# First feed-forward block: reset matmuls moved into the plain trips, with bank allocation ahead and half-width accumulation

A Trainium2 kernel in Tile, reviewed for correctness before it was run.

## The reference

~~~python
import math
import jax, jax.numpy as jnp
from jax import lax
import numpy as np
D_MODEL = 1024
BATCH = 1
SEQ = 512
DEPTH = 1
HEAD_DIM = 64
BLK = 128
RMS_EPS = 1e-6
NSA_HEADS = 8
NSA_KV_GROUPS = 2
NSA_CMP_LEN = 32
NSA_CMP_STRIDE = 16
NSA_CMP_HIDDEN = 256
NSA_SLC_LEN = 64
NSA_N_SEL = 16
NSA_WINDOW = 512
DIL_CONFIGS = ((128, 1), (512, 4), (2048, 16))
DIL_HEADS_PER_GROUP = 4
DIL_HEADS = DIL_HEADS_PER_GROUP * len(DIL_CONFIGS)
D_FF = ((8 * D_MODEL // 3 + 127) // 128) * 128
Q_NSA = NSA_HEADS * HEAD_DIM
KV_NSA = NSA_KV_GROUPS * HEAD_DIM
GATE_NSA = NSA_HEADS * 3
QKV_DIL = DIL_HEADS * HEAD_DIM
IN_DIM = Q_NSA + 6 * KV_NSA + GATE_NSA + 3 * QKV_DIL + 2 * D_MODEL
DIL_OUT = DIL_HEADS_PER_GROUP * HEAD_DIM
kernel_name = "hybrid_nsa_dilated_macaron_block"
def rms_norm(x, g):
    xf = x.astype(jnp.float32)
    y = xf * lax.rsqrt(jnp.mean(xf * xf, axis=-1, keepdims=True) + RMS_EPS)
    return (y * g.astype(jnp.float32)).astype(x.dtype)
def swiglu(x, w_gate, w_up, w_down):
    return (jax.nn.silu(x @ w_gate) * (x @ w_up)) @ w_down
def alibi_slopes(n):
    return jnp.asarray(2.0 ** (-8.0 * np.arange(1, n + 1) / n), dtype=jnp.float32)
def masked_softmax(s, mask):
    s = jnp.where(mask, s, -jnp.inf)
    m = jnp.max(s, axis=-1, keepdims=True)
    m = jnp.where(jnp.isfinite(m), m, 0.0)
    p = jnp.exp(s - m)
    den = jnp.maximum(jnp.sum(p, axis=-1, keepdims=True), 1e-30)
    return p / den, (m + jnp.log(den))[..., 0]
def banded_attention(q, k, v, n_prev, max_back, step, slopes):
    N, L, H, hd = q.shape
    G = k.shape[2]
    rep = H // G
    nb = L // BLK
    W = (n_prev + 1) * BLK
    qb = q.reshape(N, nb, BLK, G, rep, hd)
    def windows(t):
        tp = jnp.pad(t, ((0, 0), (n_prev * BLK, 0), (0, 0), (0, 0))).reshape(N, nb + n_prev, BLK, G, hd)
        return jnp.concatenate([tp[:, j:j + nb] for j in range(n_prev + 1)], axis=2)
    kw, vw = windows(k), windows(v)
    s = jnp.einsum('nbqgrd,nbkgd->nbgrqk', qb, kw, preferred_element_type=jnp.float32) * hd ** -0.5
    diff = (jnp.arange(BLK)[:, None] + n_prev * BLK) - jnp.arange(W)[None, :]
    key_abs = jnp.arange(nb)[:, None] * BLK - n_prev * BLK + jnp.arange(W)[None, :]
    s = s - slopes.reshape(G, rep)[:, :, None, None] * (diff * step).astype(jnp.float32)
    mask = ((diff >= 0) & (diff <= max_back))[None, None, None, None] & (key_abs >= 0)[None, :, None, None, None, :]
    p, lse = masked_softmax(s, mask)
    o = jnp.einsum('nbgrqk,nbkgd->nbqgrd', p.astype(v.dtype), vw).reshape(N, L, H, hd)
    lse = lse.transpose(0, 1, 4, 2, 3).reshape(N, L, H)
    return o, lse
def nsa_attention(q, k_cmp, v_cmp, k_slc, v_slc, k_win, v_win, gates,
                  pe_k, w_ck1, w_ck2, pe_v, w_cv1, w_cv2):
    B, S, H, hd = q.shape
    G = NSA_KV_GROUPS
    rep = H // G
    scale = hd ** -0.5
    slopes = alibi_slopes(H)
    sl_gr = slopes.reshape(G, rep)
    pos = jnp.arange(S)
    qg = q.reshape(B, S, G, rep, hd)
    n_cmp = (S - NSA_CMP_LEN) // NSA_CMP_STRIDE + 1
    blk_idx = jnp.arange(n_cmp)[:, None] * NSA_CMP_STRIDE + jnp.arange(NSA_CMP_LEN)[None, :]
    def compress(t, pe, w1, w2):
        tb = t[:, blk_idx] + pe[None, None, :, None, :]
        tb = tb.transpose(0, 1, 3, 2, 4).reshape(B, n_cmp, G, NSA_CMP_LEN * hd)
        return jax.nn.gelu(tb @ w1) @ w2
    kc = compress(k_cmp, pe_k, w_ck1, w_ck2)
    vc = compress(v_cmp, pe_v, w_cv1, w_cv2)
    cmp_end = jnp.arange(n_cmp) * NSA_CMP_STRIDE + NSA_CMP_LEN - 1
    dist_c = pos[:, None] - cmp_end[None, :]
    s_c = jnp.einsum('bsgrd,bcgd->bgrsc', qg, kc, preferred_element_type=jnp.float32) * scale
    s_c = s_c - sl_gr[:, :, None, None] * dist_c.astype(jnp.float32)
    p_cmp, _ = masked_softmax(s_c, dist_c >= 0)
    o_cmp = jnp.einsum('bgrsc,bcgd->bsgrd', p_cmp.astype(vc.dtype), vc).reshape(B, S, H, hd)
    n_slc = S // NSA_SLC_LEN
    c_start = jnp.arange(n_cmp) * NSA_CMP_STRIDE
    s_start = jnp.arange(n_slc) * NSA_SLC_LEN
    overlap = jnp.clip(jnp.minimum(c_start[:, None] + NSA_CMP_LEN, s_start[None, :] + NSA_SLC_LEN)
                       - jnp.maximum(c_start[:, None], s_start[None, :]), 0, None).astype(jnp.float32) / NSA_CMP_LEN
    imp = jnp.einsum('bgrsc,cj->bsgj', p_cmp, overlap)
    jb = jnp.arange(n_slc)[None, :]
    own = (pos // NSA_SLC_LEN)[:, None]
    forced = (jb == 0) | (jb == own) | (jb == own - 1)
    valid = jb * NSA_SLC_LEN <= pos[:, None]
    imp = jnp.where(forced[None, :, None, :], jnp.inf, jnp.where(valid[None, :, None, :], imp, -jnp.inf))
    n_sel = min(NSA_N_SEL, n_slc)
    _, sel = lax.top_k(imp, n_sel)
    kb = k_slc.reshape(B, n_slc, NSA_SLC_LEN, G, hd).transpose(0, 3, 1, 2, 4)
    vb = v_slc.reshape(B, n_slc, NSA_SLC_LEN, G, hd).transpose(0, 3, 1, 2, 4)
    nqb = S // BLK
    bi = jnp.arange(B)[:, None, None, None]
    gi = jnp.arange(G)[None, :, None, None]
    n_keys = n_sel * NSA_SLC_LEN
    def slc_block(args):
        qblk, selblk, qpos = args
        idx = selblk.transpose(0, 2, 1, 3)
        kg = kb[bi, gi, idx].reshape(B, G, BLK, n_keys, hd)
        vg = vb[bi, gi, idx].reshape(B, G, BLK, n_keys, hd)
        kpos = (idx[..., None] * NSA_SLC_LEN + jnp.arange(NSA_SLC_LEN)).reshape(B, G, BLK, n_keys)
        dist = qpos[None, None, :, None] - kpos
        s = jnp.einsum('bqgrd,bgqkd->bgrqk', qblk, kg, preferred_element_type=jnp.float32) * scale
        s = s - sl_gr[None, :, :, None, None] * dist[:, :, None].astype(jnp.float32)
        p, _ = masked_softmax(s, (dist >= 0)[:, :, None])
        return jnp.einsum('bgrqk,bgqkd->bqgrd', p.astype(vg.dtype), vg)
    xs = (qg.reshape(B, nqb, BLK, G, rep, hd).swapaxes(0, 1),
          sel.reshape(B, nqb, BLK, G, n_sel).swapaxes(0, 1),
          pos.reshape(nqb, BLK))
    o_slc = lax.map(slc_block, xs).swapaxes(0, 1).reshape(B, S, H, hd)
    o_win, _ = banded_attention(q, k_win, v_win, NSA_WINDOW // BLK, NSA_WINDOW - 1, 1, slopes)
    g = jax.nn.sigmoid(gates)
    return g[..., 0:1] * o_cmp + g[..., 1:2] * o_slc + g[..., 2:3] * o_win
def dilated_attention(q, k, v):
    B, S, _, hd = q.shape
    hpg = DIL_HEADS_PER_GROUP
    slopes = alibi_slopes(DIL_HEADS).reshape(len(DIL_CONFIGS), hpg)
    outs, lses = [], []
    for gidx, (window, dil) in enumerate(DIL_CONFIGS):
        Lp = -(-S // (dil * BLK)) * dil * BLK
        Ls = Lp // dil
        def strided(t):
            t = jnp.pad(t[:, :, gidx * hpg:(gidx + 1) * hpg], ((0, 0), (0, Lp - S), (0, 0), (0, 0)))
            return t.reshape(B, Ls, dil, hpg, hd).transpose(0, 2, 1, 3, 4).reshape(B * dil, Ls, hpg, hd)
        o, lse = banded_attention(strided(q), strided(k), strided(v), 1, window // dil, dil, slopes[gidx])
        outs.append(o.reshape(B, dil, Ls, hpg, hd).transpose(0, 2, 1, 3, 4).reshape(B, Lp, hpg, hd)[:, :S])
        lses.append(lse.reshape(B, dil, Ls, hpg).transpose(0, 2, 1, 3).reshape(B, Lp, hpg)[:, :S])
    w = jax.nn.softmax(jnp.stack(lses), axis=0)
    o = jnp.sum(w[..., None] * jnp.stack(outs).astype(jnp.float32), axis=0)
    return o.astype(q.dtype)
def token_mixer(h, w_in, pe_k, w_ck1, w_ck2, pe_v, w_cv1, w_cv2, w_nsa_o, w_dil_o, w_mix_out):
    B, S, _ = h.shape
    proj = h @ w_in
    sizes = [Q_NSA, 6 * KV_NSA, GATE_NSA, 3 * QKV_DIL, 2 * D_MODEL]
    q_n, kv_n, g_n, qkv_d, merge = jnp.split(proj, np.cumsum(sizes)[:-1].tolist(), axis=-1)
    q_n = q_n.reshape(B, S, NSA_HEADS, HEAD_DIM)
    kv_n = kv_n.reshape(B, S, 6, NSA_KV_GROUPS, HEAD_DIM)
    g_n = g_n.reshape(B, S, NSA_HEADS, 3)
    o_nsa = nsa_attention(q_n, kv_n[:, :, 0], kv_n[:, :, 1], kv_n[:, :, 2], kv_n[:, :, 3],
                          kv_n[:, :, 4], kv_n[:, :, 5], g_n, pe_k, w_ck1, w_ck2, pe_v, w_cv1, w_cv2)
    qkv_d = qkv_d.reshape(B, S, 3, DIL_HEADS, HEAD_DIM)
    o_dil = dilated_attention(qkv_d[:, :, 0], qkv_d[:, :, 1], qkv_d[:, :, 2])
    y_nsa = o_nsa.reshape(B, S, Q_NSA) @ w_nsa_o
    y_dil = o_dil.reshape(B, S, DIL_OUT) @ w_dil_o
    g_a, g_b = jnp.split(merge, 2, axis=-1)
    y = jax.nn.sigmoid(g_a) * y_nsa + jax.nn.sigmoid(g_b) * y_dil
    return y @ w_mix_out
def setup_inputs(seed: int = 0) -> dict:
    key = jax.random.key(seed)
    ks = iter(jax.random.split(key, 32))
    def w(shape, fan_in):
        return jax.random.normal(next(ks), (DEPTH,) + shape, jnp.float32) * fan_in ** -0.5
    def gain():
        return 1.0 + 0.01 * jax.random.normal(next(ks), (DEPTH, D_MODEL), jnp.float32)
    inp = {}
    inp["x"] = jax.random.normal(next(ks), (BATCH, SEQ, D_MODEL), jnp.float32)
    inp["ffn1_pre"] = gain()
    inp["ffn1_post"] = gain()
    inp["ffn1_w_gate"] = w((D_MODEL, D_FF), D_MODEL)
    inp["ffn1_w_up"] = w((D_MODEL, D_FF), D_MODEL)
    inp["ffn1_w_down"] = w((D_FF, D_MODEL), D_FF)
    inp["mix_pre"] = gain()
    inp["mix_post"] = gain()
    inp["w_in"] = w((D_MODEL, IN_DIM), D_MODEL)
    inp["nsa_pe_k"] = 0.1 * jax.random.normal(next(ks), (DEPTH, NSA_CMP_LEN, HEAD_DIM), jnp.float32)
    inp["nsa_w_ck1"] = w((NSA_CMP_LEN * HEAD_DIM, NSA_CMP_HIDDEN), NSA_CMP_LEN * HEAD_DIM)
    inp["nsa_w_ck2"] = w((NSA_CMP_HIDDEN, HEAD_DIM), NSA_CMP_HIDDEN)
    inp["nsa_pe_v"] = 0.1 * jax.random.normal(next(ks), (DEPTH, NSA_CMP_LEN, HEAD_DIM), jnp.float32)
    inp["nsa_w_cv1"] = w((NSA_CMP_LEN * HEAD_DIM, NSA_CMP_HIDDEN), NSA_CMP_LEN * HEAD_DIM)
    inp["nsa_w_cv2"] = w((NSA_CMP_HIDDEN, HEAD_DIM), NSA_CMP_HIDDEN)
    inp["w_nsa_o"] = w((Q_NSA, D_MODEL), Q_NSA)
    inp["w_dil_o"] = w((DIL_OUT, D_MODEL), DIL_OUT)
    inp["w_mix_out"] = w((D_MODEL, D_MODEL), D_MODEL)
    inp["ffn2_pre"] = gain()
    inp["ffn2_post"] = gain()
    inp["ffn2_w_gate"] = w((D_MODEL, D_FF), D_MODEL)
    inp["ffn2_w_up"] = w((D_MODEL, D_FF), D_MODEL)
    inp["ffn2_w_down"] = w((D_FF, D_MODEL), D_FF)
    return inp
def reference(x, ffn1_pre, ffn1_post, ffn1_w_gate, ffn1_w_up, ffn1_w_down,
              mix_pre, mix_post, w_in, nsa_pe_k, nsa_w_ck1, nsa_w_ck2,
              nsa_pe_v, nsa_w_cv1, nsa_w_cv2, w_nsa_o, w_dil_o, w_mix_out,
              ffn2_pre, ffn2_post, ffn2_w_gate, ffn2_w_up, ffn2_w_down):
    for l in range(DEPTH):
        h = rms_norm(x, ffn1_pre[l])
        x = x + 0.5 * rms_norm(swiglu(h, ffn1_w_gate[l], ffn1_w_up[l], ffn1_w_down[l]), ffn1_post[l])
        h = rms_norm(x, mix_pre[l])
        y = token_mixer(h, w_in[l], nsa_pe_k[l], nsa_w_ck1[l], nsa_w_ck2[l], nsa_pe_v[l],
                        nsa_w_cv1[l], nsa_w_cv2[l], w_nsa_o[l], w_dil_o[l], w_mix_out[l])
        x = x + rms_norm(y, mix_post[l])
        h = rms_norm(x, ffn2_pre[l])
        x = x + 0.5 * rms_norm(swiglu(h, ffn2_w_gate[l], ffn2_w_up[l], ffn2_w_down[l]), ffn2_post[l])
    return x
_drawn_inputs = setup_inputs
def setup_inputs(seed=0):
    import zlib
    import numpy as np
    out = dict(_drawn_inputs(seed))
    spreads = {}
    factors = {'ffn1_pre': 6.258,
     'ffn1_post': 8.0,
     'mix_pre': 5.249,
     'mix_post': 47.695,
     'nsa_pe_k': 8.0,
     'ffn2_pre': 64.0,
     'ffn2_post': 64.0,
     'nsa_pe_v': 8.0}
    for name, (base, spread) in spreads.items():
        noise = np.random.default_rng([zlib.crc32(name.encode()), seed]).standard_normal(out[name].shape)
        drawn = base * np.exp(spread * noise) if base else spread * noise
        out[name] = __import__('jax').numpy.asarray(drawn.astype(out[name].dtype))
    for name, factor in factors.items():
        out[name] = (out[name] * factor).astype(out[name].dtype)
    return out
~~~

## The kernel before

This version passed the check below.

Parts that the change does not touch are left out, as marked.

~~~python
from contextlib import ExitStack
import concourse.bass as bass
import concourse.tile as tile
from concourse import mybir
from concourse.masks import make_identity
F32 = mybir.dt.float32
F32R = mybir.dt.float32r
BF16 = mybir.dt.bfloat16
I32 = mybir.dt.int32
AF = mybir.ActivationFunctionType
OP = mybir.AluOpType
AX = mybir.AxisListType
PSUM = bass.MemoryType.PSUM
P = 128
D = 1024
S = 512
KT = D // P
NT = S // P
DFF = 2816
NF = DFF // P
MIX_TAIL = 8
BUSY = 19
RESET = 4
PLAIN = 2
AHEAD = 2
STAGED = 5
SHIFT = 48
KEEP = 4
X_TAGS = ("of", "of") + ("CB",) * 9
SUMS = [(p,) for p in range(11)] + [(11, 12)]
GATES_AHEAD = 4
LAG = 2
EPS = 1e-6
NCMP = 31
FILL = 1e36
FLOOR = 1e32
C_Q, C_KC, C_VC, C_KS, C_VS, C_KW, C_VW, C_G = 0, 512, 640, 768, 896, 1024, 1152, 1280
C_QD, C_KD, C_VD, C_GA = 1304, 2072, 2840, 3608
SLOTS = dict(x=8, Q=4, KA=4, KB=4, V=4, W=2, SP=11, PT=8, of=2, ring=3, CB=1, dm=1)
E_TAGS = ["Q"] * 4 + ["KA"] * 4 + ["KB"] * 4 + ["x"] * 8 + ["of"] * 2
LATER = 3
LATER_TAGS = ["KB"] * 4 + ["x"] * 4, ["KA"] * 2 + ["of"] * 2 + ["x"] * 4 + ["KB"] * 4 + ["x"] * 3 + ["SP"]
T_TAGS = ["SP"] * 11 + ["dm"]
SPLIT_TAGS = dict(X=["Q"] * 4 + ["KA"] * 2, O=["V"] * 4 + ["KA"] * 2 + ["KB"] * 4 + ["PT"] * 8 + ["W"] * 2 + ["CB", "ring"],
                  Y=["Q"] * 4 + ["KA"] * 2 + ["SP"] * 6)
HOLD_TAGS = ["SP"] * 8 + ["Q"] * 4
PS_BUFS = dict(S=3, T=2, V=1, F=2)
PS_TAGS = [t for t in PS_BUFS for _ in range(PS_BUFS[t])]
AFTER_FFN, AFTER_MIX = ("SS", "FF", "SS", "TT"), ("SS", "TT", "FF", "SV")
class Layer:
    def __init__(self, ctx, tc, a):
        self.tc, self.nc, self.a = tc, tc.nc, a
        self.pool = ctx.enter_context(tc.tile_pool(name="sb", bufs=1))
        self.psum = ctx.enter_context(tc.tile_pool(name="ps", bufs=1, space=PSUM))
# ... lines 55 to 74 left out
    def wide(self, dt=F32):
        return self.pool.tile([P, 2 * S], dt, name="CP_s", tag="CP", bufs=2)
    def slot(self, tag, dt=F32, shape=(P, S)):
        if tag == "CP":
            if not self.half:
                t = self.wide(dt)
                self.half = [t[:, S:]]
                return t[:, :S]
            return self.half.pop()
        return self.pool.tile(list(shape), dt, name=tag + "_s", tag=tag, bufs=SLOTS[tag])
    def sbt(self, tag, shape, dt=F32, bufs=1):
        return self.pool.tile(list(shape), dt, name=tag + "_t", tag=tag, bufs=bufs)
    def bank(self, tag=None):
# ... lines 88 to 90 left out
        return self.psum.tile([P, S], F32, name="pb_" + tag, tag="p" + tag, bufs=PS_BUFS[tag])
# ... lines 92 to 97 left out
    def raw(self, src, shape):
        r = self.pool.tile([P] + list(shape), F32, name="raw", tag="raw", bufs=3)
        self.nc.sync.dma_start(r, src)
        return r
    def wpair(self, shape):
        n = 1
        for s in shape:
            n *= s
        out = []
        for tag in ("whi", "wlo"):
            w = self.pool.tile([P, 1024], F32R, name=tag, tag=tag, bufs=3)[:, :n]
            if len(shape) == 2:
                w = w.rearrange("p (a b) -> p a b", b=shape[1])
            out.append(w)
        return out
    def split(self, dsthi, dstlo, src):
        self.last_cast = self.nc.scalar.copy(dsthi, src).ins
        self.last_sub = self.nc.vector.tensor_sub(dstlo, src, dsthi.bitcast(F32)).ins
    def wslots(self, src, tag):
        out = [], []
        for h in range(2):
            w = [self.slot(tag, F32R).rearrange("p (k f) -> p k f", k=4) for _ in range(2)]
            self.split(w[0], w[1], src[:, 4 * h:4 * h + 4])
            for o, v in zip(out, w):
                o.extend(v[:, k] for k in range(4))
        return out
    def ktiles(self, w):
        return [[v[:, k] for k in range(KT)] for v in w]
    def wsplit(self, src, shape):
        hi, lo = self.wpair(shape)
        self.split(hi, lo, src)
        return hi, lo
    def mm3(self, out, lhi, llo, rhi, rlo, start, stop, skip=False):
        mm = self.nc.tensor.matmul
        mm(out, lhi, rhi, start=start, stop=False, skip_group_check=skip)
        mm(out, lhi, rlo, start=False, stop=False, skip_group_check=skip)
        self.last_mm = mm(out, llo, rhi, start=False, stop=stop, skip_group_check=skip).ins
    def meansq(self, src, n, f=1.0, scale=None):
        junk = self.sbt("junk", [P, S], BF16)
        s = self.sbt("ss", [P, 1], bufs=8)
        self.nc.scalar.activation(junk[:, :n], src, AF.Square, scale=f * D ** -0.5 if scale is None else scale, accum_out=s)
        return s
    def rstd(self, parts, f=1.0):
        nc = self.nc
        eps = f * f * EPS
        v = self.sbt("rs", [P, 1], bufs=4)
        if len(parts) == 2:
            nc.vector.tensor_scalar(v, parts[0], parts[1], eps, op0=OP.add, op1=OP.add)
        else:
            nc.vector.tensor_scalar(v, parts[0], eps, None, op0=OP.add)
        r = self.sbt("rs2", [P, 1], bufs=4)
        nc.gpsimd.tensor_tensor(out=r, in0=v, in1=self.mhalf, op=OP.pow)
        return r
    def gains(self, vecs):
        out = []
        for v in vecs:
            gs = [self.slot("CP") for _ in range(2)] if v is not None else None
            for h in range(2 if gs else 0):
                self.nc.sync.dma_start(gs[h], v[h * S:(h + 1) * S].partition_broadcast(P))
            out.append(gs)
        return out
    def row_spread(self, v, tags):
# ... lines 160 to 163 left out
        for h in range(2):
            row = self.slot("SP")[0:1]
            nc.scalar.dma_start(row, v[h * S:(h + 1) * S].unsqueeze(0))
            b = self.bank(tags[h])
            nc.tensor.matmul(b, ones, row, start=True, stop=True)
            out.append(b)
        return out
    def new_xT(self, shift):
        self.xht, self.xlt = self.x_pair(shift)
        self.xh = [self.xht[:, k] for k in range(KT)]
        self.xl = [self.xlt[:, k] for k in range(KT)]
    def squares(self, t):
        return [self.meansq(x, S) for x in self.x[2 * t:2 * t + 2]]
    def norm_steps(self, t, pre, tags):
        nc = self.nc
        xn = self.sbt("tmp", [P, D], bufs=2)
        c = slice(t * P, (t + 1) * P)
        xh, xl = self.xht, self.xlt
        pt = {}
        def scale(h, r):
            hc = slice(h * S, (h + 1) * S)
            nc.vector.scalar_tensor_tensor(xn[:, hc], self.x[2 * t + h], r, pre[h], op0=OP.mult, op1=OP.mult)
        def transpose(h):
            pt[h] = self.bank(tags[h])
            for j in range(4):
                nc.tensor.transpose(pt[h][:, j * P:(j + 1) * P], xn[:, (4 * h + j) * P:(4 * h + j + 1) * P], self.ident)
        def cast(h):
            self.last_cast = nc.scalar.copy(xh[:, 4 * h:4 * h + 4, c], pt[h].rearrange("p (j c) -> p j c", j=4)).ins
        def rest(h):
            ks = slice(4 * h, 4 * h + 4)
            nc.vector.tensor_sub(xl[:, ks, c], pt[h].rearrange("p (j c) -> p j c", j=4), xh[:, ks, c].bitcast(F32))
        return scale, transpose, cast, rest
    def norm_T(self, t, pre, tags, sq=None):
# ... lines 197 to 206 left out
    def down(self, acts, wload, nk, tail, tags, post, finish):
# ... lines 208 to 211 left out
        for d in range(2):
            banks = [self.bank(tag) for tag in ("STFV", "STFS")[d]]
            held = []
            def mm(t, k, w):
                c = slice(t * P, (t + 1) * P)
                hi, lo = acts[k]
                self.mm3(banks[t], hi[:, c], lo[:, c], w[0], w[1], k == 0, k == nk - 1)
            for k0 in range(0, nk, 2):
                src = wload(d, k0)
                if d == 1 and k0 >= nk - tail:
                    for j in range(2):
                        w = [self.slot(tags.pop(0), F32R) for _ in range(2)]
# ... lines 224 to 230 left out
            if d == 0:
                gain = post()
                for t in range(NT):
                    ms0.append(self.meansq(banks[t], S))
                    nc.vector.tensor_mul(banks[t], banks[t], gain[0][0])
                    y0.append(banks[t])
                continue
            for t in range(NT):
                for k, w in held:
                    mm(t, k, w)
                if t in (1, 2) and self.pending:
                    self.pending.pop(0)()
                r = self.rstd([ms0[t], self.meansq(banks[t], S)])
                y1 = self.slot("ring")
                nc.vector.tensor_mul(y1, banks[t], gain[0][1])
                for x, y in ((self.x[2 * t], y0[t]), (self.x[2 * t + 1], y1)):
                    nc.vector.scalar_tensor_tensor(x, y, r, x, op0=OP.mult, op1=OP.add)
                finish(t, gain[1])
    def ring_of(self, gu, wd, td, tiles, loaded):
        NP = NF // 2
# ... lines 251 to 263 left out
    def refill(self, v):
        if self.order and not (len(self.order[0][0]) == 2 and any(v is u for u in self.spare)):
            key, src = self.order.pop(0)
            dst = v
            if len(key) == 2:
                dst = v[:, :src.shape[1] * S].rearrange("p (k d) -> p k d", d=S)
            self.last_refill = self.nc.sync.dma_start(dst, src).ins
            self.blocks_of[key] = v
    def raw_tile(self, shape):
        return self.pool.tile([P] + list(shape), F32, name="raw", tag="raw", bufs=3)
    def ffn(self, gu, wd, td, post, finish, xsrc, aside=None, opened=None):
        nc = self.nc
        NP = NF // 2
        later = LATER if opened else NP
        chains = {}
        def blk(p, h, f):
            return self.blocks_of[h, p, f]
        def view(w):
            return [w[:, n * S:(n + 1) * S].rearrange("p (k f) -> p k f", k=4) for n in range(2)]
        def entry(src, slots=False):
            if slots:
                hi, lo = [], []
                for n in range(2):
                    w = [self.slot("SP", F32R) for _ in range(2)]
                    self.split(w[0], w[1], src[:, n * S:(n + 1) * S])
                    for o, v in zip((hi, lo), w):
                        o.append(v.rearrange("p (k f) -> p k f", k=4))
                return hi, lo
            return [view(w) for w in self.wsplit(src, [D])]
        def mms(w, h, n, b, lo=0, hi=S):
            c = slice(lo, hi)
            for j in range(4):
                k = 4 * h + j
                self.mm3(b[:, c], w[0][n][:, j], w[1][n][:, j], self.xh[k][:, c], self.xl[k][:, c], k == 0, k == KT - 1)
        def weight_sums(p):
            put = nc.gpsimd.dma_start
            add = lambda dst, src: put(dst, src, accum_op=OP.add)
            part = lambda q, e, h: wd[e, h, :, q]
            new, one, two = p < NP, 0 <= p - 1 < NP, 0 <= p - 2
            if new:
                chains[p] = r = [self.slot("PT") for _ in range(2)]
                for e in range(2):
                    put(r[e], part(p, e, 1))
            if one:
                add(chains[p - 1][0], part(p - 1, 1, 1))
            if two:
                add(chains[p - 2][0], part(p - 2, 1, 0))
            if new:
                add(r[1], part(p, 0, 1))
                add(r[0], part(p, 0, 0))
            if one:
                put(td[0, :, p - 1], chains[p - 1][0])
            if two:
                put(td[1, :, p - 2], chains[p - 2][0])
            if new:
                for e in range(2):
                    put(td[2 + e, :, p], r[e])
        e_tags, t_tags = list(E_TAGS), list(T_TAGS)
        row = opened["row"] if opened else None
        E = []
        kept = {}
        def swiglu(dst, g, u, c):
            if row is not None:
                nc.vector.tensor_mul(g, g, row[:, c])
            nc.scalar.activation(dst, g, AF.Silu)
            nc.vector.tensor_mul(dst, dst, u)
        def sums(p, ev, od):
            h = slice(0, 256), slice(256, 512)
            x, y = self.slot(X_TAGS[p] if opened else "CB" if p < KEEP else "PT"), self.slot("ring")
            nc.vector.tensor_sub(x[:, h[0]], ev[:, h[1]], od[:, h[1]])
            nc.vector.tensor_sub(x[:, h[1]], ev[:, h[0]], ev[:, h[1]])
            nc.vector.tensor_sub(ev[:, h[1]], x[:, h[0]], ev[:, h[0]])
            nc.vector.tensor_add(y[:, 0:256], od[:, h[0]], ev[:, h[1]])
            with self.tc.issue_after(self.last_refill):
                nc.sync.dma_start(self.odram[p], od)
                if opened or p < KEEP:
                    nc.sync.dma_start(self.sxdram[p], x)
                else:
                    kept[p] = x
                nc.sync.dma_start(self.ydram[p // 2][:, h[p % 2]], y[:, 0:256])
            E.append(ev)
            if opened:
                sums_behind(ev[:, 0:1], p + 1)
        def split_even(p):
# ... lines 348 to 351 left out
        def sums_behind(src, n):
            mark = self.sbt("mark", [P, 1])
            behind = nc.gpsimd.tensor_copy(mark, src).ins
            with self.tc.issue_after(behind):
                for q in SUMS[n]:
                    weight_sums(q)
        banks = dict(opened["banks"]) if opened else {}
        if opened:
            tops = opened["tops"]
            sums_behind(row[:, 0:1], 0)
        else:
            ents = []
            self.ring_of(gu, wd, td, [self.raw_tile([2, D]) for _ in range(3)], 0)
            for f in range(2):
                for h in range(2):
# ... lines 367 to 369 left out
                    for n in range(2):
                        if h == 0:
                            banks[f, n] = self.bank("TTFS"[2 * f + n])
                        mms(w, h, n, banks[f, n], 0, 2 * P)
                    if len(ents) in (2, 3) and self.pending:
                        self.pending.pop(0)()
            self.spares()
            self.nps = 7
            for f in range(2):
                for h in range(2):
                    for n in range(2):
                        mms(ents[2 * f + h], h, n, banks[f, n], 2 * P, S)
        def entered(p, h, f):
            w = entry(blk(p, h, f))
            self.last_w = w[0][1]
            self.refill(blk(p, h, f))
            return w
        for p in range(PLAIN):
            acts = []
            for f in range(2):
                key = 2 * p + f
                if p:
                    ws = [None if (key, 0) in banks and h == 0 else entered(p, h, f) for h in range(2)]
                    bs = [banks[key, n] if (key, n) in banks else self.bank() for n in range(2)]
                    for h in range(2):
                        for n in range(2):
                            if ws[h]:
                                mms(ws[h], h, n, bs[n])
                else:
                    bs = [banks[f, n] for n in range(2)]
                act = self.slot("W" if f else "ring")
                swiglu(act, bs[0], bs[1], slice(0, S))
                acts.append(act)
            sums(p, *acts)
            if p == 0 and not opened:
                tops = self.token_sums(t_tags)
            split_even(p)
        t4 = tops["T4"]
        for m in range(len(t4)):
            n = 4 // len(t4)
            c = slice(m * n, m * n + n), slice(256, 512)
            self.split(self.xht[:, c[0], c[1]], self.xlt[:, c[0], c[1]], t4[m])
        tops.update(T4=self.xop(0, 256), B11=self.xop(0, 0), B21=self.xop(4, 0), B22=self.xop(4, 256))
        def product(w, top, b, start):
            for n in range(2):
                for j in range(4):
                    self.mm3(b[:, n * 256:(n + 1) * 256], w[0][n][:, j], w[1][n][:, j], tops[top][0](j), tops[top][1](j),
                             start and n == 0 and j == 0, False, True)
        state = {}
        def prep(p, name):
            st = state.setdefault(p, {})
            if name == "P1":
                src = blk(p, 0, 0)
            elif name == "P2":
                src = blk(p, 1, 0)
# ... lines 425 to 427 left out
                nc.vector.tensor_sub(s2, s1, blk(p, 0, 0))
                st["s"] = s1, s2
                src = s2
            elif name == "P5":
                src = st["s"][0]
            elif name == "P7":
                src = blk(p, 0, 1)
            elif name == "P4":
                src = blk(p, 1, 1)
            else:
                src = blk(p, 1, 0)
                nc.vector.tensor_sub(src, src, st["s"][1])
            st[name] = entry(src)
            if name == "P6":
                nc.vector.tensor_sub(blk(p, 0, 1), blk(p, 0, 0), blk(p, 0, 1))
                self.refill(blk(p, 0, 0))
            elif name in ("P7", "P4", "P3"):
                self.refill(src)
        def run(p, name):
            st = state[p]
            w = st.pop(name)
            bank, top = dict(P1="XB11", P2="YB21", P6="XT2", P5="ZT1", P7="XT3", P4="XT4", P3="ZB22")[name][0:1], \
                dict(P1="B11", P2="B21", P6="T2", P5="T1", P7="T3", P4="T4", P3="B22")[name]
            start = name in ("P1", "P2", "P5")
            if start:
                st[bank] = self.bank()
            with self.tc.issue_after(self.last_mm):
                if p == PLAIN and name == "P1":
                    for _ in range(RESET):
                        nc.tensor.matmul(st[bank][:, 0:256], self.last_w[:, 0], self.last_w[:, 2:4].rearrange("p k f -> p (k f)"), start=True, stop=True)
                product(w, top, st[bank], start)
        def finished(i, p, name):
            st = state[p]
            t0, t1 = slice(0, 256), slice(256, 512)
            if name in ("P1", "P6", "P7"):
                v = self.slot("V")
                nc.scalar.copy(v, st["X"])
                st[name + "c"] = v
            if name in ("P2", "P7") and "od" not in st:
                st["ev"] = self.slot(LATER_TAGS[0][p - later] if p >= later else "ring")
                st["od"] = self.slot("W")
            if name == "P2":
                v = st["P1c"]
                nc.vector.tensor_add(v, st["Y"], v)
                swiglu(st["ev"][:, t0], v[:, t0], v[:, t1], t0)
            elif name == "P7":
                nc.vector.tensor_add(v, st["Z"], v)
                swiglu(st["od"][:, t1], v[:, t0], v[:, t1], t1)
            elif name == "P4":
                b = st["X"]
                swiglu(st["od"][:, t0], b[:, t0], b[:, t1], t0)
            elif name == "P3":
                v = st["P6c"]
                nc.vector.tensor_add(v, st["Z"], v)
                swiglu(st["ev"][:, t1], v[:, t0], v[:, t1], t1)
                ev, od = st["ev"], st["od"]
                late.extend(((i + (5 if p == NP - 2 else 1), lambda: sums(p, ev, od)), (i + (5 if p == NP - 2 else 3), lambda: split_even(p))))
                del state[p]
        todo = [(PLAIN, "P1")]
        for p in range(PLAIN, NP):
            if p + 1 < NP:
                todo += [(p, n) for n in ("P2", "P6", "P5", "P7")] + [(p + 1, "P1"), (p, "P4"), (p, "P3")]
            else:
                todo += [(p, n) for n in ("P6", "P5", "P7", "P2", "P4", "P3")]
        done, first = 0, {}
        late = []
        def do_late(i):
            while late and late[0][0] <= i:
                with self.tc.issue_after(self.last_sub):
                    late.pop(0)[1]()
        for i, (p, name) in enumerate(todo):
            while done < len(todo) and done <= i + AHEAD:
                with self.tc.issue_after(self.last_sub) if done else ExitStack():
                    prep(*todo[done])
                done += 1
            do_late(i)
            run(p, name)
            if p == NP - 1 and name in ("P4", "P3"):
                k0 = 2 * len(first)
                r = self.blocks_of.pop(("B11", k0))
# ... lines 508 to 511 left out
        do_late(len(todo) + 3)
        self.ffn_down(first, E, later, kept, wd, td, post, finish, xsrc, aside, opened)
    def xop(self, k, c):
        return [lambda j, v=v: v[k + j][:, c:c + 256] for v in (self.xh, self.xl)]
    def keep_sum(self, tags, parts):
        out = [], []
# ... lines 518 to 580 left out
    def ffn_down(self, first, E, later, kept, wd, td, post, finish, xsrc, aside, opened):
        nc = self.nc
        NP = NF // 2
        tags = {n: list(v) for n, v in SPLIT_TAGS.items()}
        xh, xl = self.x_pair(0)
        parts = {"X": [], "O": [], "Y": []}
        srcs = [("X", i) for i in range(NP) if i not in kept] + [("O", i) for i in range(NP)] + [("Y", i) for i in range((NP + 1) // 2)]
        staged = {}
        def stage(n):
            for _ in range(n):
                if srcs:
                    nm, i = srcs.pop(0)
                    t = self.slot("SP")
                    d = {"X": self.sxdram, "O": self.odram, "Y": self.ydram}[nm][i]
                    c = slice(0, 256) if nm == "Y" and 2 * i + 1 == NP else slice(0, S)
                    nc.sync.dma_start(t[:, c], d[:, c])
                    staged[nm, i] = t, c
        def split_next(nm):
# ... lines 599 to 601 left out
            stage(min(2, STAGED - len(staged)))
            if nm == "X" and i < KT:
                hi, lo = xh[:, i], xl[:, i]
            else:
                hi, lo = [self.slot(tags[nm].pop(0), F32R) for _ in range(2)]
            if nm == "X" and i in kept:
                src, c = kept[i], slice(0, S)
            else:
                src, c = staged.pop((nm, i))
            self.split(hi[:, c], lo[:, c], src[:, c])
            parts[nm].append((hi, lo))
        def product(a, wname, banks, start, stop, side=None, tail=0, keep=None, between=None, ahead=None):
            held = []
            def mm(t, k, w):
                hi, lo = a(k, t)
                self.mm3(banks[t], hi, lo, w[0], w[1], start and k == 0, stop and k == NP - 1, True)
            for k0 in range(0, NP, 2):
                m = min(2, NP - k0)
                r = self.blocks_of.pop((wname, k0), None)
                src = r is not None and r[:, :m * S].rearrange("p (k d) -> p k d", d=S)
                if keep and k0 + m > NP - tail:
                    for j in range(m):
                        w = [self.slot(keep.pop(0), F32R) for _ in range(2)]
# ... lines 625 to 647 left out
            for t in range(2):
                for n, (k, w) in enumerate(held):
                    mm(t, k, w)
                    if t and n == 2 and between:
                        between(1)
                if t == 0 and between:
                    between(0)
        def half(lst, off):
# ... lines 656 to 666 left out
        with self.tc.issue_after(self.last_mm):
            product(half(E, 0), "B11", a, True, False, lambda k: k % 4 == 0 and split_next("X"), ahead=halves_of)
        u2 = [self.slot("ring") for _ in range(2)]
        for t in range(2):
            nc.scalar.copy(u2[t], a[t])
        b = [self.bank("S") for _ in range(2)]
        product(half(E, 256), "T2", b, True, True, lambda k: split_next("X"))
        for t in range(2):
            nc.vector.tensor_add(u2[t], b[t], u2[t])
        c = [self.bank("T") for _ in range(2)]
        product(half(parts["X"], 256), "T3", c, True, False, lambda k: k % 2 == 0 and split_next("O"))
        c22 = [self.slot("of") for _ in range(2)]
        for t in range(2):
            nc.vector.tensor_add(c[t], c[t], u2[t])
            nc.scalar.copy(c22[t], c[t])
        d = [self.bank("S"), self.bank("V")]
        product(half(parts["X"], 0), "T1", d, True, False, lambda k: split_next("O"))
        if aside:
            aside()
# ... lines 686 to 689 left out
        gain = post()
        product(half(parts["O"], 0), "B21", a, False, True, lambda k: split_next("Y"))
        self.pending = []
        ms = {}
# ... lines 694 to 734 left out
    def wcols(self, segs):
        w = self.a["w_in"][0]
        n = sum(s[1] for s in segs)
        r = self.pool.tile([P, KT, n], F32, name="raw", tag="raw", bufs=3)
# ... lines 739 to 902 left out
    def v_weights(self, n=280):
# ... lines 904 to 906 left out
        for k0, nk in ((0, 3), (3, 3), (6, 2)):
            r = self.pool.tile([P, nk, n], F32, name="raw", tag="raw", bufs=3)
# ... lines 909 to 913 left out
        return ws
    def v_nsa(self, ws, n=280):
        nc = self.nc
        self.vn = []
# ... lines 918 to 968 left out
    PLACE = {3: (0, 0), 2: (1, 0), 0: (1, 384), 1: (2, 0)}
    TPLACE = {0: (0, 0), 1: (1, 0), 3: (1, 384), 2: (2, 0)}
# ... lines 971 to 1118 left out
    def dil(self, fillers):
# ... lines 1120 to 1257 left out
        def transposed(g, hh):
# ... lines 1259 to 1262 left out
            if g:
                b = self.bank("T")
                for t in range(NT):
                    nc.tensor.transpose(b[:, t * P:(t + 1) * P], pr[t], self.ident)
                for m in range(2):
                    both = self.slot("PT", F32R).rearrange("p (t x q) -> p t x q", t=2, x=2)
# ... lines 1269 to 1271 left out
            for kbs in ((0, 2), (1, 3)):
                b = self.bank("T")
                o, places = 0, []
                for kk in kbs:
                    qts = [t for t in (kk, kk + 1) if t < NT]
                    for n, t in enumerate(qts):
                        blk = pr[t][:, P:2 * P] if t == kk and t > 0 else pr[t][:, 0:P]
                        nc.tensor.transpose(b[:, o + n * P:o + (n + 1) * P], blk, self.ident)
                    places.append((kk, slice(kk * P, (kk + len(qts)) * P), slice(o, o + len(qts) * P)))
                    o += len(qts) * P
# ... lines 1282 to 1285 left out
        def values(g, hh, pieces, acc):
            mm = nc.tensor.matmul
            if g == 0:
                out = self.bank("V")
                for n, (kk, qc, hi, lo) in enumerate(pieces):
                    mm(out[:, qc], value(g, kk, hh), hi, start=n == 0, stop=False, skip_group_check=True)
                    mm(out[:, qc], value(g, kk, hh), lo, start=False, stop=n == NT - 1, skip_group_check=True)
                nc.scalar.copy(acc, out)
                return
            for m, both in enumerate(pieces):
                out = self.bank("S")
                for n in range(2):
                    c = slice(n * 256, (n + 1) * 256)
                    mm(out[:, c], value(g, 2 * m + n, hh), both[:, n].rearrange("p x q -> p (x q)"), start=True, stop=True)
                av = acc.rearrange("p (n r) -> p n r", r=4)[:, :, 2 * m:2 * m + 2]
                ov = out.rearrange("p (r x n) -> p x n r", r=2, x=2)
# ... lines 1302 to 1328 left out
    def mixer(self, post, finish, sums):
# ... lines 1330 to 1335 left out
        def fill(n):
            def f():
                for _ in range(n):
                    u = next(units, None)
                    if u is not None:
                        self.merge_unit(u)
            return f
# ... lines 1343 to 1362 left out
        for d in range(KT):
            if d % 2 == 0:
                r = self.pool.tile([P, 4, 256], F32, name="raw", tag="raw", bufs=3)
# ... lines 1366 to 1373 left out
            for k in range(4):
                self.mm3(b1, w[0][:, k, c], w[1][:, k, c], self.oh[k], self.ol[k], k == 0, k == 3)
            c = slice((d % 4) * P, (d % 4 + 1) * P)
            for k in range(2):
                self.mm3(b2, w_d[0][:, k, c], w_d[1][:, k, c], self.dh[k], self.dl[k], k == 0, k == 1)
            load_gates(d + GATES_AHEAD)
            g1, g2 = gates[d]
# ... lines 1381 to 1403 left out
    def opening(self, gu, wd, td):
        nc, a = self.nc, self.a
        ET = mybir.EngineType
# ... lines 1407 to 1409 left out
        self.new_xT(SHIFT)
        xh, xl = self.xh, self.xl
        def lw(eng, k, n):
            eng.dma_start(raw[k // 4][:, k % 4:k % 4 + n], a["w0"][k * P:(k + n) * P].rearrange("(n p) f -> p n f", p=P))
# ... lines 1414 to 1430 left out
        nc.gpsimd.memset(ones, 1.0)
        banks = [self.bank(t) for t in "TTFSFS"]
        rowb = self.bank("V")
        ss = self.sbt("ssum", [P, NT])
        rs = self.sbt("srt", [P, NT])
        cols = self.sbt("scol", [P, NT])
        with self.tc.manual_schedule(engines={ET.Activation, ET.DVE, ET.PE}):
            nc.scalar.mul(rs[:, 0:1], self.mhalf, self.mhalf)
            for i in range(BUSY):
                nc.tensor.transpose(rowb[:, (i % 4) * P:(i % 4 + 1) * P], self.ident, self.ident)
            w = None
            for k in range(KT):
# ... lines 1443 to 1447 left out
                if k == 0:
                    nc.vector.tensor_copy(hi, src)
                nc.scalar.mul(xh[k], xt[k], g)
                if k:
                    nc.scalar.copy(hi, src)
                nc.vector.scalar_tensor_tensor(xl[k], xt[k], g, xh[k].bitcast(F32), op0=OP.mult, op1=OP.subtract)
                nc.vector.tensor_sub(lo, src, hi.bitcast(F32))
                if k % 2:
                    self.refill(raw[k // 4].rearrange("p (a b) s -> p a (b s)", a=2)[:, (k // 2) % 2])
                    if k < 4:
                        rows(2 + k // 2)
                for i, (l, r) in enumerate(((hi, xh[k]), (hi, xl[k]), (lo, xh[k]))):
                    for b in range(4):
                        c = slice(b * P, (b + 1) * P)
                        nc.tensor.matmul(banks[b], l[:, c], r, start=k == 0 and i == 0, stop=k == KT - 1 and i == 2)
            self.spares()
            def square(t):
                nc.scalar.activation(xn[t], xn[t], AF.Square, scale=D ** -0.5, accum_out=ss[:, t:t + 1])
            tops = {}
            sums = self.scaled_sums(list(T_TAGS), xt, gcol, tops)
            square(0)
            for k in range(4):
                nc.scalar.mul(xt[k], xt[k], gcol[:, k:k + 1])
            next(sums)
            square(1)
            w = self.wsplit(third[:, 0], [D])
            self.refill(third[:, 0])
            next(sums)
            square(2)
            next(sums)
            square(3)
            nc.vector.tensor_scalar(ss, ss, EPS, None, op0=OP.add)
            nc.gpsimd.tensor_tensor(out=rs, in0=ss, in1=self.mhalf.to_broadcast([P, NT]), op=OP.pow)
            next(sums)
            diag = self.slot("W")
            for t in range(NT):
                nc.vector.tensor_scalar(diag[:, t * P:(t + 1) * P], self.ident, rs[:, t:t + 1], None, op0=OP.mult)
            nc.vector.tensor_scalar(cols, rs, 2.0 * D ** -0.5, None, op0=OP.mult)
            next(sums)
            for n in range(2):
                for k in range(4):
                    c = slice((4 * n + k) * P, (4 * n + k + 1) * P)
                    self.mm3(banks[4 + n], w[0][:, c], w[1][:, c], xh[k], xl[k], k == 0, False)
            nc.tensor.matmul(rowb, ones, diag, start=True, stop=True)
            row = self.slot("PT")
            nc.scalar.copy(row, rowb)
        self.pending = []
        self.nps = 0
        keys = [(f, n) for f in range(3) for n in range(2)]
        return dict(banks=dict(zip(keys, banks)), row=row, rs=rs, cols=cols, tops=tops)
    def run(self, out):
        nc, a = self.nc, self.a
        self.xdram = self.tc.dram_tile([S, D], F32, name="xdram")
        self.x2dram = self.tc.dram_tile([S, D], F32, name="x2dram")
        NP = NF // 2
        td = [self.tc.dram_tile([4, P, NP, S], F32, name=f"tdram{i}") for i in range(2)]
        self.odram = self.tc.dram_tile([NP, P, S], F32, name="odram")
        self.sxdram = self.tc.dram_tile([NP, P, S], F32, name="sxdram")
        self.ydram = self.tc.dram_tile([(NP + 1) // 2, P, S], F32, name="ydram")
        opened = self.opening(a["gu1"], a["d1"], td[0])
        def boundary(post, pre, store, tags=None, shift=0):
            def load():
                return self.gains((post, pre))
            def finish(t, gain):
                if store is not None:
                    for h in range(2):
                        nc.sync.dma_start(store[t * P:(t + 1) * P, h * S:(h + 1) * S], self.x[2 * t + h])
                if pre is not None:
                    if t == 0:
                        self.new_xT(shift)
                    self.pending.append(self.norm_T(t, gain, tags[t]))
            return load, finish
        self.ffn(a["gu1"], a["d1"], td[0],
                 *boundary(a["ffn1_post"][0], a["mix_pre"][0], self.xdram, AFTER_FFN), a["x"][0], self.distances, opened)
        self.mixer(*boundary(a["mix_post"][0], a["ffn2_pre"][0], self.x2dram, AFTER_MIX, SHIFT),
                   lambda m: [self.table_sums(a["d2"], td[1], b, m - b) for b in range(0, NP, 3)])
        self.ffn(a["gu2"], a["d2"], td[1],
                 *boundary(a["ffn2_post"][0], None, out), self.x2dram)
_INS = ['x', 'ffn1_post',
# ... lines 1527 to 1533 left out
def kernel(**inputs):
    import numpy as np
    import concourse.bacc as bacc
    from concourse.bass_utils import run_bass_kernel_spmd
    nc = bacc.Bacc("TRN2", target_bir_lowering=False, num_devices=1)
    arrays, args = {}, []
    inputs = dict(inputs)
# ... lines 1541 to 1543 left out
    for i in (1, 2):
        ws = [np.asarray(inputs[f"ffn{i}_w_{n}"])[0].reshape(2, 4, P, NF // 2, 2, P) for n in ("gate", "up")]
        pairs[i] = np.stack(ws, axis=0).transpose(1, 4, 5, 3, 0, 2, 6)
        inputs[f"gu{i}"] = pairs[i].reshape(2, NF // 2, 2, P, D)
        down = np.asarray(inputs[f"ffn{i}_w_down"])[0].reshape(NF // 2, 2, P, 2, S)
        inputs[f"d{i}"] = down.transpose(1, 3, 2, 0, 4)
    inputs["w0"] = pairs[1][:, 0].transpose(0, 4, 2, 1, 3, 5).reshape(D, S)
    for name in _INS:
        a = np.ascontiguousarray(inputs[name])
        arrays[f"in_{name}_dram"] = a
        args.append(nc.dram_tensor(f"in_{name}_dram", a.shape, mybir.dt.from_np(a.dtype), kind="ExternalInput").ap())
    args.append(nc.dram_tensor("out_0_dram", (1, S, D), F32, kind="ExternalOutput").ap())
# ... lines 1556 to 1560 left out
~~~

## The change

The dummy matmuls that run before the first Strassen-style product become a helper, `reset`. In the opened feed-forward block they move earlier, to the second plain trip. There the two banks of the next feature tile are taken in advance, so the dummies can run on a bank that is about to be restarted anyway. The plain products of that trip are also issued in 256-column halves by `mms2`, with one start per bank, in the same form as the later products.

~~~diff
--- before.py
+++ after.py
@@ -126,8 +126,11 @@
     def wsplit(self, src, shape):
         hi, lo = self.wpair(shape)
         self.split(hi, lo, src)
         return hi, lo
+    def reset(self, b):
+        for _ in range(RESET):
+            self.nc.tensor.matmul(b[:, 0:256], self.last_w[:, 0], self.last_w[:, 2:4].rearrange("p k f -> p (k f)"), start=True, stop=True)
     def mm3(self, out, lhi, llo, rhi, rlo, start, stop, skip=False):
         mm = self.nc.tensor.matmul
         mm(out, lhi, rhi, start=start, stop=False, skip_group_check=skip)
         mm(out, lhi, rlo, start=False, stop=False, skip_group_check=skip)
@@ -294,8 +297,14 @@
             c = slice(lo, hi)
             for j in range(4):
                 k = 4 * h + j
                 self.mm3(b[:, c], w[0][n][:, j], w[1][n][:, j], self.xh[k][:, c], self.xl[k][:, c], k == 0, k == KT - 1)
+        def mms2(w, h, n, b):
+            for j in range(4):
+                k = 4 * h + j
+                for m in range(2):
+                    c = slice(256 * m, 256 * m + 256)
+                    self.mm3(b[:, c], w[0][n][:, j], w[1][n][:, j], self.xh[k][:, c], self.xl[k][:, c], k == 0 and m == 0, False, True)
         def weight_sums(p):
             put = nc.gpsimd.dma_start
             add = lambda dst, src: put(dst, src, accum_op=OP.add)
             part = lambda q, e, h: wd[e, h, :, q]
@@ -393,9 +402,13 @@
                     bs = [banks[key, n] if (key, n) in banks else self.bank() for n in range(2)]
                     for h in range(2):
                         for n in range(2):
                             if ws[h]:
-                                mms(ws[h], h, n, bs[n])
+                                if opened and f == 0 and n == 0:
+                                    for m in range(2):
+                                        banks[key + 1, m] = self.bank()
+                                    self.reset(banks[key + 1, 0])
+                                mms2(ws[h], h, n, bs[n])
                 else:
                     bs = [banks[f, n] for n in range(2)]
                 act = self.slot("W" if f else "ring")
                 swiglu(act, bs[0], bs[1], slice(0, S))
@@ -451,11 +464,10 @@
             start = name in ("P1", "P2", "P5")
             if start:
                 st[bank] = self.bank()
             with self.tc.issue_after(self.last_mm):
-                if p == PLAIN and name == "P1":
-                    for _ in range(RESET):
-                        nc.tensor.matmul(st[bank][:, 0:256], self.last_w[:, 0], self.last_w[:, 2:4].rearrange("p k f -> p (k f)"), start=True, stop=True)
+                if p == PLAIN and name == "P1" and not opened:
+                    self.reset(st[bank])
                 product(w, top, st[bank], start)
         def finished(i, p, name):
             st = state[p]
             t0, t1 = slice(0, 256), slice(256, 512)
@@ -1486,9 +1498,9 @@
             next(sums)
             for n in range(2):
                 for k in range(4):
                     c = slice((4 * n + k) * P, (4 * n + k + 1) * P)
-                    self.mm3(banks[4 + n], w[0][:, c], w[1][:, c], xh[k], xl[k], k == 0, False)
+                    self.mm3(banks[4 + n], w[0][:, c], w[1][:, c], xh[k], xl[k], k == 0, False, True)
             nc.tensor.matmul(rowb, ones, diag, start=True, stop=True)
             row = self.slot("PT")
             nc.scalar.copy(row, rowb)
         self.pending = []
~~~

## The check

The check is the build for the chip, then a run in the instruction-level simulator with its race detector on. The run must end, and the outputs must be finite and agree with the reference within bounds. The ways it can end:

A. it passes
B. a data race: two accesses to the same memory (SBUF, PSUM or DRAM) that nothing orders, a PSUM bank conflict among them
C. a semaphore race: a wait that different increments can meet, or an increment or clear that is not ordered with a wait and can change what the wait sees
D. deadlock or hang: instructions wait on each other for ever, whether the build finds the cycle, the simulator stops, or the run times out
E. NaN or inf turns up in an output or on the way
F. wrong values: finite, but they differ from the reference by more than the check allows
G. a read of memory that was never written or still holds another tile's data, or an access out of bounds
H. the build refuses the kernel: no space, an operand or instruction that the hardware rules do not allow, or a check of the builder such as low-precision accumulation
I. the chip stops the program with an error

## The review, before the run

**Half-width accumulation.** `mms2` starts only at `k == 0 and m == 0`. Per the Trainium skill's PSUM page, a starting matmul clears the written-bits of the whole 2 KiB bank. Columns 256:512 are therefore overwritten by their first non-starting matmul and then accumulate. `product` already uses this form. `skip_group_check` is passed, so the missing stop is harmless. In the second feed-forward call `banks` holds only keys 0 and 1, so at `p = 1` both halves of each contraction run with a proper start. Safe.

**Opening.** Banks (2,0) and (2,1) are started full width for k = 0..3 and left open. `mms2` adds k = 4..7 in halves. The added skip flag suits that. Safe.

**Reset operands.** `self.last_w` is set by `entered(1, 1, 0)` before `reset` runs. Its slices are [P,128] and [P,256], and the output is 256 columns of one bank. Safe in shape. In the second call, the guard `not opened` keeps the old place for the dummies, where `product` then starts the bank.

**Bank supply.** The opening takes T, T, F, S, F, S and V. That leaves one S bank unused among the tags visible there, so the early reset should not wait on key 2. No slot cycle is visible.

**The presence test on `banks` (least trust).** In the opened call at `p = 1, f = 0`, `key` is 2. `ws[0]` is None because the opening already did that half. At h = 1, n = 0 the new code runs `banks[key + 1, m] = self.bank()`, which inserts (3,0) and (3,1).

At f = 1, `key` is 3, and the unchanged line is evaluated:
`ws = [None if (key, 0) in banks and h == 0 else entered(p, h, f) for h in range(2)]`.
`(3, 0) in banks` is now true, so `ws[0]` is None. The dictionary means "bank already holds the h = 0 products", but here it only holds an allocated bank. Before the change key 3 was absent, so both halves ran.

Consequences for feature tile 3:
- k = 0..3 is never multiplied, for gate or up. Half of the contraction of 1024 is lost.
- No matmul with k = 0 runs, so no real start is issued on either bank.
- Bank (3,0) columns 0:256 keep the result of the last dummy and add k = 4..7 to it. Columns 256:512 get k = 4..7 alone.
- Bank (3,1) never sees a start. It adds to whatever its previous owner left wherever written-bits are set, probably an earlier up-projection.

`swiglu` then consumes these as gate and up. They form `od` for p = 1, which feeds `sums`, the odd operands and the down products. 128 of 2816 hidden features are wrong by about their own size. That is roughly a fifth or more of the RMS of the feed-forward output, and the post gain of about 8 carries it into x. This is far beyond rounding.

**Ring.** `entered(1, 0, 1)` is skipped, so its view is never refilled. Later blocks still load in order with one view fewer. The six raw halves plus spares leave enough depth for the four blocks of a pair and the next P1. A missing-key failure at build is unlikely, though `ring_of` is not shown.

**How it shows first.** The skip flag disables the group check. Tile still orders slot reuse, so no race is expected. The stale contents are most likely finite. The unstarted bank (3,1) could instead be refused as a read of an earlier tile's bytes. Finite wrong output is the likeliest result.

Chances: A 3, B 2, C 1, D 4, E 6, F 66, G 13, H 4, I 1.

Forecast: F

## The result

The version read memory that it had not written, or went out of bounds.

~~~text
RuntimeError: Attempt to read data for psum tensor pb_S_460 (id: 9) accessed memory that's potentially conflicting with
  - pb_S_137 (line 91, 
~~~

## The repair

A later version passed the same check. Against the failing version:

~~~diff
--- before.py
+++ after.py
@@ -297,19 +297,19 @@
             c = slice(lo, hi)
             for j in range(4):
                 k = 4 * h + j
                 self.mm3(b[:, c], w[0][n][:, j], w[1][n][:, j], self.xh[k][:, c], self.xl[k][:, c], k == 0, k == KT - 1)
         def mms2(w, h, n, b):
             for j in range(4):
                 k = 4 * h + j
                 for m in range(2):
                     c = slice(256 * m, 256 * m + 256)
-                    self.mm3(b[:, c], w[0][n][:, j], w[1][n][:, j], self.xh[k][:, c], self.xl[k][:, c], k == 0 and m == 0, False, True)
+                    self.mm3(b[:, c], w[0][n][:, j], w[1][n][:, j], self.xh[k][:, c], self.xl[k][:, c], k == 0 and m == 0, k == KT - 1, True)
         def weight_sums(p):
             put = nc.gpsimd.dma_start
             add = lambda dst, src: put(dst, src, accum_op=OP.add)
             part = lambda q, e, h: wd[e, h, :, q]
             new, one, two = p < NP, 0 <= p - 1 < NP, 0 <= p - 2
             if new:
                 chains[p] = r = [self.slot("PT") for _ in range(2)]
                 for e in range(2):
                     put(r[e], part(p, e, 1))
@@ -388,31 +388,30 @@
                 for h in range(2):
                     for n in range(2):
                         mms(ents[2 * f + h], h, n, banks[f, n], 2 * P, S)
         def entered(p, h, f):
             w = entry(blk(p, h, f))
             self.last_w = w[0][1]
             self.refill(blk(p, h, f))
             return w
         for p in range(PLAIN):
-            acts = []
+            acts, fresh = [], []
             for f in range(2):
                 key = 2 * p + f
                 if p:
                     ws = [None if (key, 0) in banks and h == 0 else entered(p, h, f) for h in range(2)]
-                    bs = [banks[key, n] if (key, n) in banks else self.bank() for n in range(2)]
+                    bs = [banks[key, n] for n in range(2)] if (key, 0) in banks else fresh or [self.bank() for _ in range(2)]
                     for h in range(2):
                         for n in range(2):
                             if ws[h]:
                                 if opened and f == 0 and n == 0:
-                                    for m in range(2):
-                                        banks[key + 1, m] = self.bank()
-                                    self.reset(banks[key + 1, 0])
+                                    fresh.extend(self.bank() for _ in range(2))
+                                    self.reset(fresh[0])
                                 mms2(ws[h], h, n, bs[n])
                 else:
                     bs = [banks[f, n] for n in range(2)]
                 act = self.slot("W" if f else "ring")
                 swiglu(act, bs[0], bs[1], slice(0, S))
                 acts.append(act)
             sums(p, *acts)
             if p == 0 and not opened:
                 tops = self.token_sums(t_tags)
~~~

## Which parts matter

Each of these was run through the same check:

- only the part of the repair at lines 306 to 306 (from `self.mm3(b[:, c], w[0][n][:, j], w[1][n][:, j], self.xh[k][:, c], self`) of the failing version: read memory that it had not written, or went out of bounds, as before
- only the part of the repair at lines 397 to 397 (from `acts = []`) of the failing version: read memory that it had not written, or went out of bounds, as before
- the repair without its part at lines 306 to 306 (from `self.mm3(b[:, c], w[0][n][:, j], w[1][n][:, j], self.xh[k][:, c], self`) of the failing version: passed the check
- the repair without its part at lines 402 to 402 (from `bs = [banks[key, n] if (key, n) in banks else self.bank() for n in ran`) of the failing version: passed the check
- the repair without its part at lines 407 to 409 (from `for m in range(2):`) of the failing version: read memory that it had not written, or went out of bounds, as before

## Why

The fault is that one dictionary carries two meanings. In the plain trips of `ffn`, an entry in `banks` means that the bank was handed over with its h = 0 products already in it. The unchanged line relies on that: `ws = [None if (key, 0) in banks and h == 0 else entered(p, h, f) for h in range(2)]`. The change stores bare allocations in the same dictionary with `banks[key + 1, m] = self.bank()`.

**Order of events**, in the first (opened) call at `p = 1`:

1. At f = 0, `key` is 2. The opening already issued k = 0..3 for (2,0) and (2,1), so `ws[0]` is None.
2. At h = 1, n = 0 the new code inserts (3,0) and (3,1). It then calls `reset` on (3,0) only.
3. At f = 1, `key` is 3. `(3, 0) in banks` is now true, so `ws[0]` is None and `entered(1, 0, 1)` never runs.
4. `mms2` runs only for h = 1, that is for k = 4..7. Its start is `k == 0 and m == 0`, so neither bank gets a start from it.

Bank (3,0) has at least the dummies' `start=True`. That clears the written-bits of the whole bank, so columns 256:512 are overwritten and columns 0:256 add to the tile's own dummy result. Neither reads another tile's bytes.

Bank (3,1) has no start at all. Its first matmul finds bits that the slot's earlier owner set, so it accumulates, and accumulating is a read. Those bytes still belong to the earlier tile. The tool reports this as a read for `pb_S_460` in conflict with `pb_S_137 (line 91, `. Line 91 is the `self.psum.tile` call in `bank`, and the `pb_S` in both names is formed there, so both are banks from the same helper.

The message is cut, and the tag selection in `bank` is left out. That `pb_S_460` is (3,1), and which bank `pb_S_137` was, is therefore inferred. `PS_BUFS` gives eight banks and the opening takes seven, so at most one of the two new tiles could get an untouched bank.

**The repair.** The part at lines 407 to 409 is decisive. It writes `fresh.extend(self.bank() for _ in range(2))` and resets `fresh[0]`, so `banks` no longer contains key 3. Then `ws[0]` is `entered(1, 0, 1)`, k = 0 is multiplied, and both banks get a start. Without this part the repair fails as before. It needs `acts, fresh = [], []` (line 397) for the name; that line alone changes nothing.

This is a cure and not a silencing. It also restores the half contraction k = 0..3 of feature tile 3, which the check never got far enough to compare.

The `bs` line (402) makes the tile use the `fresh` banks. Without it the repair still passes: key 3 then takes two further banks from `bank()`, and the dummies write a bank whose result nobody uses. So 402 serves the design and not the failure. The stop flag at line 306 has nothing to do with it, since the repair passes without it and it alone does not help. Lines 397 and 407 to 409 by themselves, without both 306 and 402, were not run.

## On a chip

Yes, it would do harm. By the PSUM page of the Trainium skill, a matmul without `first_mm` adds to whatever PSUM holds where the written-bit is set and raises no error, so (3,1) would sum onto an earlier result. By the code, k = 0..3 of feature tile 3 would also be missing, giving silently wrong values; no chip run is shown.

## The review in hindsight

The review named the cause exactly: the presence test on `banks`, the skipped h = 0 half, and "Bank (3,1) never sees a start." It then forecast F where the result was G.

The step that went wrong is the one from "The stale contents are most likely finite", which nothing shown contradicts, to "Finite wrong output is the likeliest result." It weighed what the sum would be worth at the output, and ranked that above the chance that the accumulating matmul would be refused.

The refusal was mentioned and given 13. Its own sentence decides the order: "It adds to whatever its previous owner left wherever written-bits are set". Adding is a read of another tile's bytes, and the simulator refuses that at the matmul, long before any output is compared.

Its own count in "Bank supply" pointed the same way. Seven of eight banks were taken and two more were asked for, so at least one of the two had to be a reused slot, though the count alone does not say that it was the one for (3,1).

## What to carry to other kernels

When a change inserts entries into a dictionary or list, find every membership test on it and ask what presence means there. Here presence meant "half the sum is already done", and the new entries meant only "allocated".

For each PSUM tile, point to the matmul that starts it on every path. If nothing else has written the tile before it, a first matmul without a start reads whatever the slot's earlier owner left where written-bits are set: the simulator refuses that read, and a chip adds to it without an error. When such a bank has been found and its slot had an earlier owner that left the bits set, expect the refused read before any comparison of values.
